# A change to a kernel

A Trainium2 kernel in Tile. Each change is traced through the code before it is run; then its result is given, and at the end why.

## The inputs

From the reference program:

~~~python
D_MODEL = 2048
BATCH = 1
SEQ = 256
DEPTH = 2
HEAD_DIM = 128
H_FOX = 6
H_DSA = 6
H_MEM = 4
D_FOX = H_FOX * HEAD_DIM
D_DSA = H_DSA * HEAD_DIM
D_MEMG = H_MEM * HEAD_DIM
D_MIX = D_FOX + D_DSA + D_MEMG
IDX_HEADS = 16
IDX_DIM = 64
INDEX_TOPK = 256
N_MEM = 256
Q_BLOCK = 128
ROPE_THETA = 10000.0
LN_EPS = 1e-5
ALPHA = (2 * DEPTH) ** 0.25
BETA = (8 * DEPTH) ** -0.25
NEG = -1e30
SPLITS = (
    D_FOX, D_FOX, D_FOX, D_FOX, H_FOX,
    D_DSA, D_DSA, D_DSA, D_DSA,
    IDX_HEADS * IDX_DIM, IDX_DIM, IDX_HEADS,
    D_MEMG, D_MEMG,
)
N_IN = sum(SPLITS)
DEPTH_2 = 1
N_ATTN_HEADS = 8
ATTN_WIDTH = N_ATTN_HEADS * HEAD_DIM
CONV_CHANNELS = D_MODEL - ATTN_WIDTH
CONV_GROUPS = 8
MIX_WIDTH = ATTN_WIDTH + CONV_CHANNELS
IN_COLS = 3 * ATTN_WIDTH + 2 * CONV_CHANNELS
MOBA_BLOCK = 256
MOBA_TOPK = 3
Q_CHUNK = 64
CONV_WIDTH = 31
D_FF = 4 * D_MODEL
RMS_EPS = 1e-6
_drawn_inputs = setup_inputs
def setup_inputs(seed=0):
    out = dict(first_inputs(seed))
    for name, value in second_inputs(seed + 1).items():
        if name != "x":
            out[name + "_2"] = value
    return out
def setup_inputs(seed=0):
    import zlib
    import numpy as np
    out = dict(_drawn_inputs(seed))
    spreads = {}
    factors = {'mem': 3.115,
     'w_mem_kv': 3.066,
     'g_mix_pre_2': 3.09,
     'b_glu_2': 3.892,
     'ln_conv_g_2': 40.175,
     'ln_conv_b_2': 37.521,
     'g_mix_post_2': 10.23,
     'g_ffn_pre_2': 35.426,
     'g_ffn_post_2': 56.217,
     'b_dw_2': 6.479}
    for name, (base, spread) in spreads.items():
        noise = np.random.default_rng([zlib.crc32(name.encode()), seed]).standard_normal(out[name].shape)
        drawn = base * np.exp(spread * noise) if base else spread * noise
        out[name] = __import__('jax').numpy.asarray(drawn.astype(out[name].dtype))
    for name, factor in factors.items():
        out[name] = (out[name] * factor).astype(out[name].dtype)
    return out
~~~

## The kernel

This version passes the check below. Parts that the changes do not touch are left out, as marked.

~~~python
import math
from contextlib import ExitStack
import numpy as np
import concourse.bass as bass
import concourse.tile as tile
from concourse import mybir
from concourse._compat import with_exitstack
F32 = mybir.dt.float32
F32R = mybir.dt.float32r
AF = mybir.ActivationFunctionType
ALU = mybir.AluOpType
AX = mybir.AxisListType
P = 128
S = 256
D = 2048
KT = 16
HD = 128
ALPHA = 4.0 ** 0.25
# ... lines 19 to 24 stand in the diff
def hybrid_then_conformer(
    ctx, tc, x_tok, x_t, mem_t, w_small, w_in, w_kv, w_out, b_fg, ln_g, ln_b,
    w_in2, w_out2, w_ff1, w_ff2, b_glu, g_pre, g_post, g_fpre, g_fpost,
    cvec, consts, out,
):
    nc = tc.nc
    V, A, T, SY = nc.vector, nc.scalar, nc.tensor, nc.sync
    one = ctx.enter_context(tc.tile_pool(name="one", bufs=1))
    pool = ctx.enter_context(tc.tile_pool(name="work", bufs=2))
    psum = ctx.enter_context(tc.tile_pool(name="psum", bufs=2, space=bass.MemoryType.PSUM))
    def sb(tag, shape, bufs, dt=F32):
        return pool.tile(shape, dt, name=tag, tag=tag, bufs=bufs)
    def ps(tag, bufs):
        return psum.tile([P, 512], F32, name=tag, tag=tag, bufs=bufs)
    def mm_ps():
        return ps("mm", 4)
    def sc_ps():
        return ps("sc", 2)
    def tp_ps():
        return ps("tp", 2)
    cst = one.tile([P, CN], F32, name="cst")
    mask = cst[:, 0:384]
    dist = cst[:, 384:768]
    ident = cst[:, 768:896]
    tri = cst[:, 896:1024]
    cos128 = cst[:, 1024:1152].rearrange("p (t d) -> p t d", t=2)
    sin128 = cst[:, 1152:1280].rearrange("p (t d) -> p t d", t=2)
    cos64 = cst[:, 1280:1344].rearrange("p (t d) -> p t d", t=2)
    sin64 = cst[:, 1344:1408].rearrange("p (t d) -> p t d", t=2)
    ones = cst[:, 1408:1536]
    RNG = ((0, 128), (128, 384))
    background = []
    def run_background(n):
        for _ in range(n):
            if background:
                background.pop(0)()
# ... lines 61 to 95 stand in the diff
            T.transpose(pt[:, j * P:(j + 1) * P], src[:, j * P:(j + 1) * P], ident)
        return pt
    def to_split(src, grp, t):
        pt = transpose4(src)
        hi, lo = grp
        ts = slice(t * P, (t + 1) * P)
        v = pt.rearrange("p (k c) -> p k c", k=4)
        A.copy(hi[:, :, ts], v)
# ... lines 104 to 119 stand in the diff
        dv = dst.rearrange("p (h two d) -> p h two d", h=nh, two=2)
        x1, x2 = sv[:, :, 0, :], sv[:, :, 1, :]
        shp = [P, nh, half]
        cb = cos[:, t:t + 1, :].to_broadcast(shp)
        sbc = sin[:, t:t + 1, :].to_broadcast(shp)
        a = sb("rt", [P, 256], 4)
        b = sb("rt", [P, 256], 4)
        av = a[:, :nh * half].rearrange("p (h d) -> p h d", h=nh)
        bv = b[:, :nh * half].rearrange("p (h d) -> p h d", h=nh)
        V.tensor_tensor(av, x1, cb, op=ALU.mult)
        V.tensor_tensor(bv, x2, sbc, op=ALU.mult)
        V.tensor_tensor(dv[:, :, 0, :], av, bv, op=ALU.subtract)
        c = sb("rt", [P, 256], 4)
        d = sb("rt", [P, 256], 4)
        cv = c[:, :nh * half].rearrange("p (h d) -> p h d", h=nh)
        dv2 = d[:, :nh * half].rearrange("p (h d) -> p h d", h=nh)
        V.tensor_tensor(cv, x2, cb, op=ALU.mult)
        V.tensor_tensor(dv2, x1, sbc, op=ALU.mult)
        V.tensor_tensor(dv[:, :, 1, :], cv, dv2, op=ALU.add)
    def attention(qT, kT, v, bias, causal, emit):
        sp = sc_ps()
        if causal:
            rng = RNG
            T.matmul(sp[:, 0:128], qT[:, 0:128], kT[:, 0:128], start=True, stop=True)
            T.matmul(sp[:, 128:384], qT[:, 128:256], kT, start=True, stop=True)
# ... lines 145 to 152 stand in the diff
            s = sb("s", [P, 384], 3)
            bias(s, sp)
        nmx = sb("nmx", [P, 2], 3)
        p = sb("p", [P, 512], 2)
        for t in range(2):
            a, b = rng[t]
            V.tensor_reduce(nmx[:, t:t + 1], s[:, a:b], AX.X, ALU.max, negate=True)
            A.activation(p[:, a:b], s[:, a:b], AF.Exp, bias=nmx[:, t:t + 1])
        nb = 3 if causal else 4
        pt = transpose4(p, nb)
        pT = sb("pT", [P, 512], 2)
        A.copy(pT[:, :nb * P], pt[:, :nb * P])
        po = tp_ps()
        blocks = ((0,), (1, 2)) if causal else ((0, 1), (2, 3))
        for t in range(2):
            bl = blocks[t]
            for i, j in enumerate(bl):
                T.matmul(po[:, t * 256:t * 256 + 129], pT[:, j * P:(j + 1) * P], v[:, i, :],
                         start=(i == 0), stop=(i == len(bl) - 1))
        pv = po.rearrange("p (t c) -> p t c", t=2)
        rec = sb("rec", [P, 2], 3)
# ... lines 174 to 226 stand in the diff
        iw = sb("iw", [P, 2, 16], 1)
# ... lines 228 to 241 stand in the diff
            e = sb("fl", [P, 2, 6], 8)
            A.activation(e, na, AF.Exp)
            u = sb("fl", [P, 2, 6], 8)
            V.tensor_scalar(u, e, 1.0, None, op0=ALU.add)
            ln = sb("fl", [P, 2, 6], 8)
            A.activation(ln, u, AF.Ln)
            r = sb("fl", [P, 2, 6], 8)
            V.reciprocal(r, u)
            V.tensor_scalar(u, u, 1.0, None, op0=ALU.subtract)
            V.tensor_tensor(e, e, u, op=ALU.subtract)
            V.tensor_tensor(e, e, r, op=ALU.mult)
            V.tensor_tensor(ln, ln, e, op=ALU.add)
            V.tensor_scalar(z, z, 0.0, None, op0=ALU.min)
            V.tensor_tensor(z, z, ln, op=ALU.subtract)
            cp = tp_ps()
            T.matmul(cp[:, 0:6], tri, z[:, 0, :], start=True, stop=True)
            T.matmul(cp[:, 8:14], ones, z[:, 0, :], start=True, stop=False)
# ... lines 259 to 461 stand in the diff
    def conv_group(g):
        acc = sb("rt", [P, S], 4)
        def tap(i):
            def f():
                src = hT[:, g, i:i + S]
                if i == 0:
                    V.tensor_scalar(acc, src, cv[:, g, 0:1], cv[:, g, TAPS:TAPS + 1],
                                    op0=ALU.mult, op1=ALU.add)
                else:
                    V.scalar_tensor_tensor(acc, src, cv[:, g, i:i + 1], acc, op0=ALU.mult, op1=ALU.add)
            return f
        for i in range(TAPS):
            background.append(tap(i))
        def back():
            pt = tp_ps()
            for t in range(2):
                T.transpose(pt[:, t * P:(t + 1) * P], acc[:, t * P:(t + 1) * P], ident)
            for t in range(2):
# ... lines 480 to 548 stand in the diff
                g = i * 4 + c
# ... lines 550 to 617 stand in the diff
        w = w[:, cols]
    k, n = w.shape
    return np.ascontiguousarray(w.reshape(k // P, P, n // 512, 512).transpose(2, 1, 0, 3))
def _constants():
    q = np.arange(P)[:, None]
    m0 = np.arange(128)[None, :] <= q
    m1 = np.arange(256)[None, :] <= q + 128
    causal = np.concatenate([m0, m1], 1)
    mask = np.where(causal, 0.0, NEG)
    d = np.concatenate([np.arange(128)[None, :] - q, np.arange(256)[None, :] - (q + 128)], 1)
    dist = np.where(causal, d, -1e33)
    ident = np.eye(P)
    tri = (np.arange(P)[:, None] <= np.arange(P)[None, :]).astype(np.float32)
    def rope(half):
        inv = np.float32(10000.0) ** (-np.arange(half, dtype=np.float32) / np.float32(half))
        ang = np.arange(S, dtype=np.float32)[:, None] * inv.astype(np.float32)[None, :]
        lay = lambda a: a.reshape(2, P, half).transpose(1, 0, 2).reshape(P, 2 * half)
        return lay(np.cos(ang)), lay(np.sin(ang))
    c128, s128 = rope(64)
    c64, s64 = rope(32)
    return np.concatenate(
        [mask, dist, ident, tri, c128, s128, c64, s64, np.ones((P, P))], 1).astype(np.float32)
def _layout(inp):
    f = {k: np.asarray(v) for k, v in inp.items()}
    off = np.cumsum([0, 768, 768, 768, 768, 6, 768, 768, 768, 768, 1024, 64, 16, 512, 512])
# ... lines 643 to 650 stand in the diff
    w_in = f["w_in"]
    a = np.arange
    uc = cat([cat([3072 + 256 * j + a(256), 4096 + 256 * j + a(256)]) for j in range(4)])
    qkv = cat([cat([b * 1024 + 512 * j + a(512) for b in range(3)]) for j in range(2)])
    gcol = uc - 3072
    per = lambda v: np.ascontiguousarray(v.reshape(-1, 8, P).transpose(2, 1, 0))
    cvec = cat([per(f["w_dw_2"][0]), per(f["b_dw_2"]), per(f["ln_conv_g_2"]), per(f["ln_conv_b_2"])], 2)
    ff2 = f["w_ff2_2"][0].reshape(4, D, D)
    return [
        tok(f["x"]), tr(f["x"]), tr(f["mem"]),
        np.stack([w_in[l][:, small].reshape(KT, P, 86).transpose(1, 0, 2) for l in range(2)]),
        np.stack([_chunks(w_in[l], cols) for l in range(2)]),
        np.stack([_chunks(f["w_mem_kv"][l]) for l in range(2)]),
        np.stack([_chunks(f["w_out"][l]) for l in range(2)]),
        np.ascontiguousarray(np.broadcast_to(f["b_forget"][None], (P, 2, 6))),
        f["ln_gain"], f["ln_bias"],
        _chunks(f["w_in_2"][0], cat([uc, qkv])),
# ... lines 668 to 672 left out
        cvec, _constants(),
    ]
def kernel(**inputs):
# ... lines 676 to 679 left out
    for i, a in enumerate(_layout(inputs)):
# ... lines 681 to 683 left out
        args.append(nc.dram_tensor(name, a.shape, mybir.dt.from_np(a.dtype), kind="ExternalInput").ap())
    args.append(nc.dram_tensor("out_0_dram", (P, 2, D), F32, kind="ExternalOutput").ap())
# ... lines 686 to 689 left out
    return np.ascontiguousarray(got.transpose(1, 0, 2)).reshape(1, S, D)
~~~

## The check

Each version is built for the chip and then run in the instruction-level simulator with its race detector on. The run must end, and the outputs must be finite and agree with the reference within bounds. A version can fail by a data race, a semaphore race, a deadlock, NaN or inf, wrong values, a read of memory that it has not written, or a refusal by the build. The simulator fills memory that was never written with NaN and refuses most reads of bytes that still belong to an earlier tile. Tile gives a tile its slot at its first write; tiles of one tag take their slots in the order in which the code first writes them, while other ready work may be reordered; a deadlock over slots is found when the kernel is built.

## Change 1, to the kernel above

~~~diff
--- before.py
+++ after.py
@@ -19,6 +19,9 @@
 NEG = -1e30
 KS = 2
 NSUB = KT // KS
+HP = 300
+NW = 3
+NKB = 10
 TAPS = 31
 CN = 1536
 @with_exitstack
@@ -61,35 +64,77 @@
     def split(src, hi, lo):
         A.copy(hi, src)
         V.tensor_tensor(lo, src, hi.bitcast(F32), op=ALU.subtract)
-    def load_t(src):
-        gs = []
-        for g in range(4):
-            raw = sb("raw", [P, 4, S], 4)
-            SY.dma_start(raw, src[:, g * 4:(g + 1) * 4, :])
-            hi = sb("xs", [P, 4, S], 8, F32R)
-            lo = sb("xs", [P, 4, S], 8, F32R)
+    def load_group(src, g, tag, bufs):
+        raw = sb("raw", [P, 4, S], 4)
+        SY.dma_start(raw, src[:, g * 4:(g + 1) * 4, :])
+        grp = new_group(tag, bufs)
+        with tc.high_priority(HP):
+            split(raw, *grp)
+        return grp
+    def load_t(src, tag, bufs):
+        return [load_group(src, g, tag, bufs) for g in range(4)]
+    def load_w(w, s, tags):
+        raw = sb("raw", [P, KS, 512], 4)
+        SY.dma_start(raw, w[:, s * KS:(s + 1) * KS, :])
+        (ht, hn), (lt, ln) = tags
+        hi = sb(ht, [P, KS, 512], hn, F32R)
+        lo = sb(lt, [P, KS, 512], ln, F32R)
+        with tc.high_priority(HP):
             split(raw, hi, lo)
-            gs.append((hi, lo))
-        return gs
-    def proj(xg, w, n, done, per_sub=0):
+        return hi, lo
+    W_TAGS = (("whi", NW), ("wlo", NW))
+    X_TAGS = (("xs", 8), ("xs", 8))
+    K_TAGS = (("kb", NKB), ("kb", NKB))
+    LAST = [X_TAGS] * 4 + [K_TAGS] + [W_TAGS] * 3
+    FIRST = [K_TAGS] * 5 + [W_TAGS] * 3
+    def products(o, xs, t, k, hi, lo):
+        xh, xl = xs
+        ts = slice(t * P, (t + 1) * P)
+        T.matmul(o, xh[:, k % 4, ts], hi, start=(k == 0), stop=False)
+        T.matmul(o, xh[:, k % 4, ts], lo, start=False, stop=False)
+        T.matmul(o, xl[:, k % 4, ts], hi, start=False, stop=(k == KT - 1))
+    def proj(xg, w, done, per_sub=0, fetch=None):
         pss = [mm_ps(), mm_ps()]
         for s in range(NSUB):
-            raw = sb("raw", [P, KS, 512], 4)
-            SY.dma_start(raw[:, :, :n], w[:, s * KS:(s + 1) * KS, :])
-            hi = sb("whi", [P, KS, 512], 3, F32R)
-            lo = sb("wlo", [P, KS, 512], 3, F32R)
-            split(raw[:, :, :n], hi[:, :, :n], lo[:, :, :n])
+            if fetch is not None and s % 2 == 0:
+                xg.append(fetch(s // 2))
+            hi, lo = load_w(w, s, W_TAGS)
             for kk in range(KS):
                 k = s * KS + kk
-                xh, xl = xg[k // 4]
                 for t in range(2):
-                    o = pss[t][:, :n]
-                    ts = slice(t * P, (t + 1) * P)
-                    T.matmul(o, xh[:, k % 4, ts], hi[:, kk, :n], start=(k == 0), stop=False)
-                    T.matmul(o, xh[:, k % 4, ts], lo[:, kk, :n], start=False, stop=False)
-                    T.matmul(o, xl[:, k % 4, ts], hi[:, kk, :n], start=False, stop=(k == KT - 1))
+                    products(pss[t], xg[k // 4], t, k, hi[:, kk, :], lo[:, kk, :])
             run_background(per_sub)
-        done(pss)
+        for t in range(2):
+            done(t, pss[t])
+    def proj_by_tile(xg, w, done, tags, before=None):
+        ws = [load_w(w, s, tags[s]) for s in range(NSUB)]
+        for t in range(2):
+            if before is not None:
+                before(t)
+            o = mm_ps()
+            for k in range(KT):
+                hi, lo = ws[k // KS]
+                products(o, xg[k // 4], t, k, hi[:, k % KS, :], lo[:, k % KS, :])
+            done(t, o)
+    def proj_small(xg, w, n, done):
+        ws = []
+        for s in range(2):
+            raw = sb("raw", [P, 8, 128], 4)
+            SY.dma_start(raw[:, :, :n], w[:, s * 8:(s + 1) * 8, :])
+            hi = sb("whi", [P, 8, 128], NW, F32R)
+            lo = sb("wlo", [P, 8, 128], NW, F32R)
+            with tc.high_priority(HP):
+                split(raw[:, :, :n], hi[:, :, :n], lo[:, :, :n])
+            ws.append((hi, lo))
+        o = mm_ps()[:n, 0:S]
+        for k in range(KT):
+            hi, lo = ws[k // 8]
+            xh, xl = xg[k // 4]
+            wh, wl = hi[:, k % 8, :n], lo[:, k % 8, :n]
+            T.matmul(o, wh, xh[:, k % 4, :], start=(k == 0), stop=False)
+            T.matmul(o, wh, xl[:, k % 4, :], start=False, stop=False)
+            T.matmul(o, wl, xh[:, k % 4, :], start=False, stop=(k == KT - 1))
+        done(o)
     def transpose4(src, n=4):
         pt = tp_ps()
         for j in range(n):
@@ -104,16 +149,17 @@
         V.tensor_tensor(lo[:, :, ts], v, hi[:, :, ts].bitcast(F32), op=ALU.subtract)
     def new_group(tag, bufs):
         return (sb(tag, [P, 4, S], bufs, F32R), sb(tag, [P, 4, S], bufs, F32R))
-    NKB = 10
     def head_tiles(src_tok, dst, t, scales):
         pt = transpose4(src_tok)
         v = pt.rearrange("p (k c) -> p k c", k=4)
         ts = slice(t * P, (t + 1) * P)
-        for lo_, hi_, sc_ in scales:
-            if sc_ is None:
-                A.copy(dst[:, lo_:hi_, ts], v[:, lo_:hi_, :])
+        for a, b, sc in scales:
+            if sc is None:
+                A.copy(dst[:, a:b, ts], v[:, a:b, :])
             else:
-                A.mul(dst[:, lo_:hi_, ts], v[:, lo_:hi_, :], sc_)
+                A.mul(dst[:, a:b, ts], v[:, a:b, :], sc)
+    def kb_tile():
+        return sb("kb", [P, 4, S], NKB)
     SCALE = HD ** -0.5
     def rope(src, dst, cos, sin, t, nh, half):
         sv = src.rearrange("p (h two d) -> p h two d", h=nh, two=2)
@@ -145,8 +191,7 @@
         else:
             rng = ((0, 256), (256, 512))
             for t in range(2):
-                T.matmul(sp[:, t * 256:(t + 1) * 256], qT[:, t * P:(t + 1) * P], kT,
-                         start=True, stop=True)
+                T.matmul(sp[:, t * 256:(t + 1) * 256], qT[:, t * P:(t + 1) * P], kT, start=True, stop=True)
         if bias is None:
             s = sp
         else:
@@ -174,53 +219,51 @@
         V.reciprocal(rec, pv[:, :, 128])
         for t in range(2):
             emit(t, pv[:, t, 0:128], rec[:, t:t + 1])
-    def v_tile(chunk_ps):
+    def v_tile():
         vt = sb("v", [P, 2, 4, 129], 4)
         V.memset(vt[:, :, :, 128:129], 1.0)
-        for t in range(2):
-            A.copy(vt[:, t, :, 0:128], chunk_ps[t].rearrange("p (h d) -> p h d", h=4))
-        return vt
+        def fill(t, ps_):
+            A.copy(vt[:, t, :, 0:128], ps_.rearrange("p (h d) -> p h d", h=4))
+        return vt, fill
     def row512(src):
-        g = sb("gb", [P, 512], 3)
+        g = sb("gb", [P, 512], 2)
         SY.dma_start(g, src.to_broadcast([P, 512]))
         return g
     def rstd_of(v, n):
-        s = sb("sm", [P, 2], 8)
+        s = sb("sm", [P, n], 8)
         A.activation(s, v, AF.Sqrt)
-        r = sb("sm", [P, 2], 8)
+        r = sb("sm", [P, n], 8)
         V.reciprocal(r, s)
-        u = sb("sm", [P, 2], 8)
+        u = sb("sm", [P, n], 8)
         V.tensor_tensor(u, r, r, op=ALU.mult)
         V.tensor_tensor(u, u, v, op=ALU.mult)
         V.tensor_scalar(u, u, -0.5, 1.5, op0=ALU.mult, op1=ALU.add)
-        r2 = sb("sm", [P, 2], 8)
+        r2 = sb("sm", [P, n], 8)
         V.tensor_tensor(r2, r, u, op=ALU.mult)
         return r2
-    xg = load_t(mem_t)
-    memg = xg
-    SY.dma_start(cst, consts)
     x = one.tile([P, 2, D], F32, name="x")
-    SY.dma_start(x, x_tok)
     cv = one.tile([P, 8, TAPS + 3], F32, name="cv")
-    SY.dma_start(cv, cvec)
     bfg = one.tile([P, 2, 6], F32, name="bfg")
-    SY.dma_start(bfg, b_fg)
-    def mem_proj(l, mg):
-        res = {}
-        def kdone(pss):
-            mk = sb("kb", [P, 4, S], NKB)
-            for t in range(2):
-                tok = sb("tok", [P, 512], 4)
-                A.copy(tok, pss[t])
-                head_tiles(tok, mk, t, ((0, 4, None),))
-            res["k"] = mk
-        def vdone(pss):
-            res["v"] = v_tile(pss)
-        proj(mg, w_kv[l, 0], 512, kdone)
-        proj(mg, w_kv[l, 1], 512, vdone)
-        return res
+    def qk_done(grp, scales, roped=False):
+        def f(t, pss):
+            tok = sb("tok", [P, 512], 4)
+            if roped:
+                rope(pss, tok, cos128, sin128, t, 4, 64)
+            else:
+                A.copy(tok, pss)
+            head_tiles(tok, grp, t, scales)
+        return f
+    def mem_proj(l, first):
+        mk = kb_tile()
+        mv, fill = v_tile()
+        mg = []
+        proj(mg, w_kv[l, 0], qk_done(mk, ((0, 4, None),)),
+             fetch=lambda g: load_group(mem_t, g, *(("xs", 8) if first else ("kb", NKB))))
+        if first:
+            SY.dma_start(cst, consts)
+        proj(mg, w_kv[l, 1], fill)
+        return mk, mv
     def hybrid(l, xg, mem):
-        idx = {}
         score = sb("score", [P, 384], 1)
         biasd = sb("biasd", [P, 384], 1)
         c = sb("c", [P, 2, 6], 1)
@@ -228,14 +271,19 @@
         ikT = sb("ikT", [P, S], 1)
         def small_done(pss):
             z = sb("fl", [P, 2, 6], 8)
+            raw = sb("tok", [P, 512], 4)
+            A.copy(raw[0:86, 0:S], pss[0:86, 0:S])
             for t in range(2):
+                ts = slice(t * P, (t + 1) * P)
+                pt = tp_ps()
+                T.transpose(pt[:, 0:86], raw[0:86, ts], ident[0:86, 0:86])
                 ik = sb("tok", [P, 512], 4)
-                rope(pss[t][:, 0:64], ik[:, 0:64], cos64, sin64, t, 1, 32)
+                rope(pt[:, 0:64], ik[:, 0:64], cos64, sin64, t, 1, 32)
                 V.tensor_copy(ik[:, 64:128], ik[:, 0:64])
-                pt = transpose4(ik, 1)
-                A.copy(ikT[:, t * P:(t + 1) * P], pt[:, 0:P])
-                V.tensor_scalar(iw[:, t, :], pss[t][:, 64:80], 0.03125, None, op0=ALU.mult)
-                V.tensor_tensor(z[:, t, :], pss[t][:, 80:86], bfg[:, l, :], op=ALU.add)
+                V.tensor_scalar(iw[:, t, :], pt[:, 64:80], 0.03125, None, op0=ALU.mult)
+                V.tensor_tensor(z[:, t, :], pt[:, 80:86], bfg[:, l, :], op=ALU.add)
+                pt2 = transpose4(ik, 1)
+                A.copy(ikT[:, ts], pt2[:, 0:P])
             na = sb("fl", [P, 2, 6], 8)
             V.tensor_scalar(na, z, -1.0, None, op0=ALU.mult)
             V.tensor_tensor(na, na, z, op=ALU.min)
@@ -259,203 +307,173 @@
             T.matmul(cp[:, 8:14], tri, z[:, 1, :], start=False, stop=True)
             for t in range(2):
                 V.tensor_copy(c[:, t, :], cp[:, t * 8:t * 8 + 6])
-        proj(xg, w_small[l], 86, small_done)
-        def iq_done(j):
-            def f(pss):
-                qt = sb("kb", [P, 4, S], NKB)
+        proj_small(xg, w_small[l], 86, small_done)
+        V.tensor_copy(score, mask)
+        def index_scores(j, qt):
+            for h in range(8):
+                hh = j * 8 + h
+                rows = slice((h % 2) * 64, (h % 2) * 64 + 64)
+                sp = sc_ps()
+                q = qt[rows, h // 2, :]
+                T.matmul(sp[:, 0:128], q[:, 0:128], ikT[rows, 0:128], start=True, stop=True)
+                T.matmul(sp[:, 128:384], q[:, 128:256], ikT[rows, :], start=True, stop=True)
+                rl = sb("s", [P, 384], 3)
+                A.activation(rl, sp[:, 0:384], AF.Relu)
                 for t in range(2):
-                    tok = sb("tok", [P, 512], 4)
-                    rope(pss[t], tok, cos64, sin64, t, 8, 32)
-                    head_tiles(tok, qt, t, ((0, 4, None),))
-                if j == 0:
-                    V.tensor_copy(score, mask)
-                for h in range(8):
-                    hh = j * 8 + h
-                    r0 = (h % 2) * 64
-                    sp = sc_ps()
-                    q = qt[r0:r0 + 64, h // 2, :]
-                    T.matmul(sp[:, 0:128], q[:, 0:128], ikT[r0:r0 + 64, 0:128], start=True, stop=True)
-                    T.matmul(sp[:, 128:384], q[:, 128:256], ikT[r0:r0 + 64, :], start=True, stop=True)
-                    rl = sb("s", [P, 384], 3)
-                    A.activation(rl, sp[:, 0:384], AF.Relu)
-                    for t in range(2):
-                        a, b = RNG[t]
-                        V.scalar_tensor_tensor(score[:, a:b], rl[:, a:b], iw[:, t, hh:hh + 1],
-                                               score[:, a:b], op0=ALU.mult, op1=ALU.add)
-                if j == 1:
-                    for t in range(2):
-                        a, b = RNG[t]
-                        for _ in range(8):
-                            m8 = sb("m8", [P, 8], 2)
-                            V.max(m8, score[:, a:b])
-                            V.match_replace(score[:, a:b], m8, score[:, a:b], -3e38)
-                    V.tensor_scalar(biasd, score, -2e38, NEG, op0=ALU.is_gt, op1=ALU.mult)
-                    V.tensor_tensor(biasd, biasd, mask, op=ALU.add)
-            return f
+                    a, b = RNG[t]
+                    V.scalar_tensor_tensor(score[:, a:b], rl[:, a:b], iw[:, t, hh:hh + 1],
+                                           score[:, a:b], op0=ALU.mult, op1=ALU.add)
+        def select():
+            for t in range(2):
+                a, b = RNG[t]
+                for _ in range(8):
+                    m8 = sb("m8", [P, 8], 2)
+                    V.max(m8, score[:, a:b])
+                    V.match_replace(score[:, a:b], m8, score[:, a:b], -3e38)
+            V.tensor_scalar(biasd, score, -2e38, NEG, op0=ALU.is_gt, op1=ALU.mult)
+            V.tensor_tensor(biasd, biasd, mask, op=ALU.add)
         for j in range(2):
-            proj(xg, w_in[l, j], 512, iq_done(j))
+            qt = kb_tile()
+            def iq_done(t, pss, qt=qt):
+                tok = sb("tok", [P, 512], 4)
+                rope(pss, tok, cos64, sin64, t, 8, 32)
+                head_tiles(tok, qt, t, ((0, 4, None),))
+            proj(xg, w_in[l, j], iq_done)
+            index_scores(j, qt)
+        select()
         o = sb("big", [P, 2, D], 1)
         def store_o(col):
             def emit(t, pv, rec):
                 V.tensor_scalar(o[:, t, col:col + 128], pv, rec, None, op0=ALU.mult)
             return emit
-        dqk = {}
-        def qk_done(store, j, roped):
-            mixed = j == 2
-            sc = ((0, 2, SCALE), (2, 4, None)) if mixed else ((0, 4, SCALE if j == 0 else None),)
-            def f(pss):
-                kb = sb("kb", [P, 4, S], NKB)
-                for t in range(2):
-                    tok = sb("tok", [P, 512], 4)
-                    if roped:
-                        rope(pss[t], tok, cos128, sin128, t, 4, 64)
-                    else:
-                        A.copy(tok, pss[t])
-                    head_tiles(tok, kb, t, sc)
-                store[j] = kb
-            return f
+        mq = kb_tile()
+        proj(xg, w_in[l, 2], qk_done(mq, ((0, 4, SCALE),)))
+        for h in range(4):
+            attention(mq[:, h, :], mem[0][:, h, :], mem[1][:, :, h, :], None, False, store_o(1536 + h * 128))
+        QK = (((0, 4, SCALE),), ((0, 4, None),), ((0, 2, SCALE), (2, 4, None)))
         def q_of(st, h):
             return st[0][:, h, :] if h < 4 else st[2][:, h - 4, :]
         def k_of(st, h):
             return st[1][:, h, :] if h < 4 else st[2][:, h - 2, :]
+        dqk = [kb_tile() for _ in range(3)]
         for j in range(3):
-            proj(xg, w_in[l, 2 + j], 512, qk_done(dqk, j, True))
-        vt = {}
-        def dsa_heads(hs):
-            for h in hs:
-                def bias(s, sp):
-                    V.tensor_tensor(s, sp[:, 0:384], biasd, op=ALU.add)
-                attention(q_of(dqk, h), k_of(dqk, h), vt[h // 4][:, :, h % 4, :], bias, True,
-                          store_o(768 + h * 128))
-        def dv_done(j):
-            def f(pss):
-                vt[j] = v_tile(pss)
-                dsa_heads(range(4) if j == 0 else range(4, 6))
-            return f
-        for j in range(2):
-            proj(xg, w_in[l, 5 + j], 512, dv_done(j))
-        def fv_done(pss):
-            vt[2] = v_tile(pss)
-        proj(xg, w_in[l, 7], 512, fv_done)
-        fqk = {}
-        def fv(h):
-            return vt[1][:, :, 2 + h, :] if h < 2 else vt[2][:, :, h - 2, :]
-        def fox_heads(hs):
-            for h in hs:
-                cp = tp_ps()
+            proj(xg, w_in[l, 3 + j], qk_done(dqk[j], QK[j], True))
+        def dsa_head(h, v):
+            def bias(s, sp):
+                V.tensor_tensor(s, sp[:, 0:384], biasd, op=ALU.add)
+            attention(q_of(dqk, h), k_of(dqk, h), v, bias, True, store_o(768 + h * 128))
+        vt = [None] * 3
+        for j in range(3):
+            vt[j], fill = v_tile()
+            proj(xg, w_in[l, 6 + j], fill)
+            if j < 2:
+                for h in range(4 * j, min(4 * j + 4, 6)):
+                    dsa_head(h, vt[j][:, :, h % 4, :])
+        def fox_head(h):
+            v = vt[1][:, :, 2 + h, :] if h < 2 else vt[2][:, :, h - 2, :]
+            cp = tp_ps()
+            for t in range(2):
+                T.matmul(cp[:, t * P:(t + 1) * P], c[:, t, h:h + 1].to_broadcast([P, P]), ident,
+                         start=True, stop=True)
+            nck = sb("nck", [P, 384], 2)
+            V.tensor_tensor(nck[:, 0:128], mask[:, 0:128], cp[:, 0:128], op=ALU.subtract)
+            V.tensor_tensor(nck[:, 128:384], mask[:, 128:384], cp[:, 0:256], op=ALU.subtract)
+            def bias(s, sp):
                 for t in range(2):
-                    T.matmul(cp[:, t * P:(t + 1) * P], c[:, t, h:h + 1].to_broadcast([P, P]), ident,
-                             start=True, stop=True)
-                nck = sb("nck", [P, 384], 2)
-                V.tensor_tensor(nck[:, 0:128], mask[:, 0:128], cp[:, 0:128], op=ALU.subtract)
-                V.tensor_tensor(nck[:, 128:384], mask[:, 128:384], cp[:, 0:256], op=ALU.subtract)
-                def bias(s, sp):
-                    for t in range(2):
-                        a, b = RNG[t]
-                        V.scalar_tensor_tensor(s[:, a:b], nck[:, a:b], c[:, t, h:h + 1], sp[:, a:b],
-                                               op0=ALU.add, op1=ALU.add)
-                attention(q_of(fqk, h), k_of(fqk, h), fv(h), bias, True, store_o(h * 128))
+                    a, b = RNG[t]
+                    V.scalar_tensor_tensor(s[:, a:b], nck[:, a:b], c[:, t, h:h + 1], sp[:, a:b],
+                                           op0=ALU.add, op1=ALU.add)
+            attention(q_of(fqk, h), k_of(fqk, h), v, bias, True, store_o(h * 128))
+        fqk = [kb_tile() for _ in range(3)]
         for j in range(3):
-            inner = qk_done(fqk, j, False)
-            def f(pss, inner=inner, j=j):
-                inner(pss)
-                if j == 1:
-                    fox_heads(range(4))
-                if j == 2:
-                    fox_heads(range(4, 6))
-            proj(xg, w_in[l, 8 + j], 512, f)
-        def mq_done(pss):
-            kb = sb("kb", [P, 4, S], NKB)
-            for t in range(2):
+            proj(xg, w_in[l, 9 + j], qk_done(fqk[j], QK[j]))
+            for h in ((), range(4), range(4, 6))[j]:
+                fox_head(h)
+        yg = []
+        for j in range(4):
+            grp = new_group("kb", NKB)
+            def gate_done(t, pss, j=j, grp=grp):
                 tok = sb("tok", [P, 512], 4)
-                A.copy(tok, pss[t])
-                head_tiles(tok, kb, t, ((0, 4, SCALE),))
-            for h in range(4):
-                attention(kb[:, h, :], mem["k"][:, h, :], mem["v"][:, :, h, :], None, False,
-                          store_o(1536 + h * 128))
-        proj(xg, w_in[l, 11], 512, mq_done)
-        yg = []
-        def gate_done(j):
-            def f(pss):
-                grp = new_group("kb", NKB)
-                for t in range(2):
-                    tok = sb("tok", [P, 512], 4)
-                    A.activation(tok, pss[t], AF.Silu)
-                    V.tensor_tensor(tok, tok, o[:, t, j * 512:(j + 1) * 512], op=ALU.mult)
-                    to_split(tok, grp, t)
-                yg.append(grp)
-            return f
-        for j in range(4):
-            proj(xg, w_in[l, 12 + j], 512, gate_done(j))
+                A.activation(tok, pss, AF.Silu)
+                V.tensor_tensor(tok, tok, o[:, t, j * 512:(j + 1) * 512], op=ALU.mult)
+                to_split(tok, grp, t)
+            proj(xg, w_in[l, 12 + j], gate_done)
+            yg.append(grp)
+        gain = sb("big", [P, 2, D], 1)
+        SY.dma_start(gain[:, 0, :], ln_g[l:l + 1, :].to_broadcast([P, D]))
+        SY.dma_start(gain[:, 1, :], ln_b[l:l + 1, :].to_broadcast([P, D]))
         st = sb("st", [P, 2, 4, 6], 1)
         def out_done(n):
-            def f(pss):
-                for t in range(2):
-                    z = x[:, t, n * 512:(n + 1) * 512]
-                    V.scalar_tensor_tensor(z, z, ALPHA, pss[t], op0=ALU.mult, op1=ALU.add)
-                    V.bn_stats(st[:, t, n, :], z)
+            def f(t, pss):
+                z = x[:, t, n * 512:(n + 1) * 512]
+                V.scalar_tensor_tensor(z, z, ALPHA, pss, op0=ALU.mult, op1=ALU.add)
+                V.bn_stats(st[:, t, n, :], z)
+                if n == 3:
+                    norm(t)
             return f
-        for n in range(4):
-            proj(yg, w_out[l, n], 512, out_done(n))
-        mv = sb("mv", [P, 2, 2], 1)
-        for t in range(2):
-            V.bn_aggr(mv[:, t, :], st[:, t, :, :])
-        ve = sb("sm", [P, 2], 8)
-        V.tensor_scalar(ve, mv[:, :, 1], 1e-5, None, op0=ALU.add)
-        rs = rstd_of(ve, 2)
-        groups = []
-        for n in range(4):
-            g = row512(ln_g[l:l + 1, n * 512:(n + 1) * 512])
-            b = row512(ln_b[l:l + 1, n * 512:(n + 1) * 512])
-            if l == 0:
-                grp = new_group("xs", 8)
-                groups.append(grp)
-            for t in range(2):
-                z = x[:, t, n * 512:(n + 1) * 512]
-                V.scalar_tensor_tensor(z, z, mv[:, t, 0:1], g, op0=ALU.subtract, op1=ALU.mult)
-                V.scalar_tensor_tensor(z, z, rs[:, t:t + 1], b, op0=ALU.mult, op1=ALU.add)
-                if l == 0:
-                    to_split(z, grp, t)
-        return groups
-    def rms_scale(ss):
-        v = sb("sm", [P, 2], 8)
-        V.tensor_reduce(v, ss, AX.X, ALU.add)
+        def norm(t):
+            mv = sb("mv", [P, 2], 2)
+            V.bn_aggr(mv, st[:, t, :, :])
+            ve = sb("sm", [P, 1], 8)
+            V.tensor_scalar(ve, mv[:, 1:2], 1e-5, None, op0=ALU.add)
+            rs = rstd_of(ve, 1)
+            for n in range(4):
+                sl = slice(n * 512, (n + 1) * 512)
+                z = x[:, t, sl]
+                V.scalar_tensor_tensor(z, z, mv[:, 0:1], gain[:, 0, sl], op0=ALU.subtract, op1=ALU.mult)
+                V.scalar_tensor_tensor(z, z, rs, gain[:, 1, sl], op0=ALU.mult, op1=ALU.add)
+                after(t, n)
+        for n in range(3):
+            proj(yg, w_out[l, n], out_done(n))
+        if l == 0:
+            groups = [new_group("xs", 8) for _ in range(4)]
+            def after(t, n):
+                to_split(x[:, t, n * 512:(n + 1) * 512], groups[n], t)
+            proj(yg, w_out[l, 3], out_done(3))
+            return groups
+        pre = Rms(g_pre)
+        after = pre.piece
+        proj_by_tile(yg, w_out[l, 3], out_done(3), LAST)
+        return pre.groups
+    class Rms:
+        def __init__(self, gain):
+            self.gain = [sb("v", [P, 1024], 4) for _ in range(2)]
+            for i in range(2):
+                SY.dma_start(self.gain[i], gain[:, i * 1024:(i + 1) * 1024].to_broadcast([P, 1024]))
+            self.groups = [None] * 4
+            self.ss = sb("ss", [P, 2, 4], 2)
+        def piece(self, t, n):
+            sq_piece(self.ss, x[:, t, n * 512:(n + 1) * 512], t, n)
+            if n == 3:
+                self.finish(t)
+        def finish(self, t):
+            rs = rms_scale(self.ss, t)
+            for n in range(4):
+                if t == 0:
+                    self.groups[n] = new_group("xs", 8)
+                f = sb("tok", [P, 512], 4)
+                V.scalar_tensor_tensor(f, x[:, t, n * 512:(n + 1) * 512], rs,
+                                       self.gain[n // 2][:, n % 2 * 512:n % 2 * 512 + 512],
+                                       op0=ALU.mult, op1=ALU.mult)
+                to_split(f, self.groups[n], t)
+    def rms_scale(ss, t):
+        v = sb("sm", [P, 1], 8)
+        V.tensor_reduce(v, ss[:, t, :], AX.X, ALU.add)
         V.tensor_scalar(v, v, 1.0 / D, 1e-6, op0=ALU.mult, op1=ALU.add)
-        return rstd_of(v, 2)
+        return rstd_of(v, 1)
     def sq_piece(ss, src, t, n):
         j = sb("tok", [P, 512], 4)
         A.activation(j, src, AF.Square, accum_out=ss[:, t, n:n + 1])
-    def rms_pre(gain):
-        ss = sb("ss", [P, 2, 4], 2)
-        for n in range(4):
-            for t in range(2):
-                sq_piece(ss, x[:, t, n * 512:(n + 1) * 512], t, n)
-        rs = rms_scale(ss)
-        groups = []
-        for n in range(4):
-            g = row512(gain[:, n * 512:(n + 1) * 512])
-            grp = new_group("xs", 8)
-            for t in range(2):
-                f = sb("tok", [P, 512], 4)
-                V.scalar_tensor_tensor(f, x[:, t, n * 512:(n + 1) * 512], rs[:, t:t + 1], g,
-                                       op0=ALU.mult, op1=ALU.mult)
-                to_split(f, grp, t)
-            groups.append(grp)
-        return groups
-    m0 = mem_proj(0, memg)
-    xg = load_t(x_t)
+    m0 = mem_proj(0, True)
+    SY.dma_start(bfg, b_fg)
+    xg = load_t(x_t, "xs", 8)
+    SY.dma_start(x, x_tok)
+    SY.dma_start(cv, cvec)
     xg = hybrid(0, xg, m0)
-    memg = []
-    for g in range(4):
-        raw = sb("raw", [P, 4, S], 4)
-        SY.dma_start(raw, mem_t[:, g * 4:(g + 1) * 4, :])
-        grp = new_group("kb", NKB)
-        split(raw, *grp)
-        memg.append(grp)
-    m1 = mem_proj(1, memg)
-    hybrid(1, xg, m1)
-    ag = rms_pre(g_pre)
+    m1 = mem_proj(1, False)
+    ag = hybrid(1, xg, m1)
     NP = 30
+    QK2 = (((0, 4, SCALE),), ((0, 4, None),))
     hT = sb("big", [P, 8, NP + S], 1)
     V.memset(hT[:, :, 0:NP], 0.0)
     ct = [sb("v", [P, 1024], 4) for _ in range(2)]
@@ -480,69 +498,55 @@
                 A.copy(ct[t][:, g * P:(g + 1) * P], pt[:, t * P:(t + 1) * P])
         background.append(back)
     def u_done(j):
-        def f(pss):
-            gb = row512(b_glu[:, j * 512:(j + 1) * 512])
-            pt = tp_ps()
-            for t in range(2):
-                u = sb("tok", [P, 512], 4)
-                V.tensor_tensor(u, pss[t], gb, op=ALU.add)
-                A.activation(u[:, 256:512], u[:, 256:512], AF.Sigmoid)
-                V.tensor_tensor(u[:, 0:256], u[:, 0:256], u[:, 256:512], op=ALU.mult)
-                for c in range(2):
-                    T.transpose(pt[:, (c * 2 + t) * P:(c * 2 + t + 1) * P], u[:, c * P:(c + 1) * P], ident)
-            A.copy(hT[:, 2 * j:2 * j + 2, NP:NP + S], pt.rearrange("p (c t) -> p c t", c=2))
-            conv_group(2 * j)
-            conv_group(2 * j + 1)
+        gb = row512(b_glu[:, j * 512:(j + 1) * 512])
+        def f(t, pss):
+            u = sb("tok", [P, 512], 4)
+            V.tensor_tensor(u, pss, gb, op=ALU.add)
+            A.activation(u[:, 256:512], u[:, 256:512], AF.Sigmoid)
+            V.tensor_tensor(u[:, 0:256], u[:, 0:256], u[:, 256:512], op=ALU.mult)
+            pt = transpose4(u, 2)
+            A.copy(hT[:, 2 * j:2 * j + 2, NP + t * P:NP + (t + 1) * P],
+                   pt[:, 0:256].rearrange("p (c t) -> p c t", c=2))
+            if t == 1:
+                conv_group(2 * j)
+                conv_group(2 * j + 1)
         return f
-    for j in range(4):
-        proj(ag, w_in2[j], 512, u_done(j), per_sub=4)
-    qs, ks, yg = {}, {}, []
-    def qk2_done(store, j, sc):
-        def f(pss):
-            kb = sb("kb", [P, 4, S], NKB)
-            for t in range(2):
-                tok = sb("tok", [P, 512], 4)
-                A.copy(tok, pss[t])
-                head_tiles(tok, kb, t, ((0, 4, sc),))
-            store[j] = kb
-        return f
-    def v2_done(j):
-        def f(pss):
-            vt = v_tile(pss)
-            grp = new_group("kb", NKB)
-            y = [sb("tok", [P, 512], 4) for _ in range(2)]
-            for h in range(4):
-                hh = j * 4 + h
-                slope = 2.0 ** (-8.0 * (hh + 1) / 8)
-                def bias(s, sp):
-                    V.scalar_tensor_tensor(s, dist, slope, sp[:, 0:384], op0=ALU.mult, op1=ALU.add)
-                def emit(t, pv, rec):
-                    V.tensor_scalar(y[t][:, h * P:(h + 1) * P], pv, rec, None, op0=ALU.mult)
-                attention(qs[j][:, h, :], ks[j][:, h, :], vt[:, :, h, :], bias, True, emit)
-            for t in range(2):
-                to_split(y[t], grp, t)
-            yg.append(grp)
-        return f
+    proj_by_tile(ag, w_in2[0], u_done(0), FIRST)
+    for j in range(1, 4):
+        proj(ag, w_in2[j], u_done(j), per_sub=4)
+    yg = []
     for j in range(2):
-        proj(ag, w_in2[4 + 3 * j], 512, qk2_done(qs, j, SCALE), per_sub=4)
-        proj(ag, w_in2[5 + 3 * j], 512, qk2_done(ks, j, None), per_sub=4)
-        proj(ag, w_in2[6 + 3 * j], 512, v2_done(j), per_sub=4)
+        qs, ks = kb_tile(), kb_tile()
+        proj(ag, w_in2[4 + 3 * j], qk_done(qs, QK2[0]), per_sub=4)
+        proj(ag, w_in2[5 + 3 * j], qk_done(ks, QK2[1]), per_sub=4)
+        vt, fill = v_tile()
+        proj(ag, w_in2[6 + 3 * j], fill, per_sub=4)
+        grp = new_group("kb", NKB)
+        y = [sb("tok", [P, 512], 4) for _ in range(2)]
+        for h in range(4):
+            slope = 2.0 ** (-8.0 * (j * 4 + h + 1) / 8)
+            def bias(s, sp):
+                V.scalar_tensor_tensor(s, dist, slope, sp[:, 0:384], op0=ALU.mult, op1=ALU.add)
+            def emit(t, pv, rec):
+                V.tensor_scalar(y[t][:, h * P:(h + 1) * P], pv, rec, None, op0=ALU.mult)
+            attention(qs[:, h, :], ks[:, h, :], vt[:, :, h, :], bias, True, emit)
+        for t in range(2):
+            to_split(y[t], grp, t)
+        yg.append(grp)
     run_background(len(background))
     st = sb("st", [P, 2, 4, 6], 1)
-    mv = sb("mv", [P, 2, 2], 1)
+    cg = [new_group("kb", NKB) for _ in range(2)]
     for t in range(2):
         for i in range(2):
             V.bn_stats(st[:, t, i, :], ct[t][:, i * 512:(i + 1) * 512])
-        V.bn_aggr(mv[:, t, :], st[:, t, 0:2, :])
-    ve = sb("sm", [P, 2], 8)
-    V.tensor_scalar(ve, mv[:, :, 1], 1e-5, None, op0=ALU.add)
-    rs = rstd_of(ve, 2)
-    for i in range(2):
-        grp = new_group("kb", NKB)
-        for t in range(2):
+        mv = sb("mv", [P, 2], 2)
+        V.bn_aggr(mv, st[:, t, 0:2, :])
+        ve = sb("sm", [P, 1], 8)
+        V.tensor_scalar(ve, mv[:, 1:2], 1e-5, None, op0=ALU.add)
+        rs = rstd_of(ve, 1)
+        for i in range(2):
             z = sb("tok", [P, 512], 4)
-            V.tensor_scalar(z, ct[t][:, i * 512:(i + 1) * 512], mv[:, t, 0:1], rs[:, t:t + 1],
-                            op0=ALU.subtract, op1=ALU.mult)
+            V.tensor_scalar(z, ct[t][:, i * 512:(i + 1) * 512], mv[:, 0:1], rs, op0=ALU.subtract, op1=ALU.mult)
             pt = transpose4(z)
             y = sb("tok", [P, 512], 4)
             for c in range(4):
@@ -550,68 +554,71 @@
                 A.activation(y[:, c * P:(c + 1) * P], pt[:, c * P:(c + 1) * P], AF.Silu,
                              scale=cv[:, g, TAPS + 1:TAPS + 2], bias=cv[:, g, TAPS + 2:TAPS + 3])
             ts = slice(t * P, (t + 1) * P)
-            yv = y.rearrange("p (k c) -> p k c", k=4)
-            split(yv, grp[0][:, :, ts], grp[1][:, :, ts])
-        yg.append(grp)
-    def add_normed(src, gain_rows, run):
-        ss = sb("ss", [P, 2, 4], 2)
-        run(ss)
-        return rms_scale(ss)
+            split(y.rearrange("p (k c) -> p k c", k=4), cg[i][0][:, :, ts], cg[i][1][:, :, ts])
+    yg += cg
     mg = sb("big", [P, 2, D], 1)
     ss = sb("ss", [P, 2, 4], 2)
     def out2_done(n):
-        def f(pss):
-            g = row512(g_post[:, n * 512:(n + 1) * 512])
-            for t in range(2):
-                sq_piece(ss, pss[t], t, n)
-                V.tensor_tensor(mg[:, t, n * 512:(n + 1) * 512], pss[t], g, op=ALU.mult)
+        g = row512(g_post[:, n * 512:(n + 1) * 512])
+        def f(t, pss):
+            sq_piece(ss, pss, t, n)
+            V.tensor_tensor(mg[:, t, n * 512:(n + 1) * 512], pss, g, op=ALU.mult)
+            if n == 3:
+                rs = rms_scale(ss, t)
+                for m in range(4):
+                    z = x[:, t, m * 512:(m + 1) * 512]
+                    V.scalar_tensor_tensor(z, mg[:, t, m * 512:(m + 1) * 512], rs, z,
+                                           op0=ALU.mult, op1=ALU.add)
+                    ffn.piece(t, m)
         return f
-    for n in range(4):
-        proj(yg, w_out2[n], 512, out2_done(n))
-    rs = rms_scale(ss)
-    for n in range(4):
-        for t in range(2):
-            z = x[:, t, n * 512:(n + 1) * 512]
-            V.scalar_tensor_tensor(z, mg[:, t, n * 512:(n + 1) * 512], rs[:, t:t + 1], z,
-                                   op0=ALU.mult, op1=ALU.add)
-    fg = rms_pre(g_fpre)
+    for n in range(3):
+        proj(yg, w_out2[n], out2_done(n))
+    ffn = Rms(g_fpre)
+    proj_by_tile(yg, w_out2[3], out2_done(3), LAST)
+    fg = ffn.groups
     acc = sb("big", [P, 2, D], 1)
-    ss = sb("ss", [P, 2, 4], 2)
+    fss = sb("ss", [P, 2, 4], 2)
     for r in range(4):
         hg = []
-        def ff1_done(pss):
+        for j in range(4):
             grp = new_group("kb", NKB)
-            for t in range(2):
+            def ff1_done(t, pss):
                 tok = sb("tok", [P, 512], 4)
-                A.activation(tok, pss[t], AF.Relu)
+                A.activation(tok, pss, AF.Relu)
                 V.tensor_tensor(tok, tok, tok, op=ALU.mult)
                 to_split(tok, grp, t)
+            if r == 0 and j == 0:
+                proj_by_tile(fg, w_ff1[0], ff1_done, FIRST)
+            else:
+                proj(fg, w_ff1[r * 4 + j], ff1_done)
             hg.append(grp)
-        for j in range(4):
-            proj(fg, w_ff1[r * 4 + j], 512, ff1_done)
         def ff2_done(n):
-            def f(pss):
+            if r == 3:
+                g = row512(g_fpost[:, n * 512:(n + 1) * 512])
+            def f(t, pss):
+                a = acc[:, t, n * 512:(n + 1) * 512]
+                if r == 0:
+                    A.copy(a, pss)
+                else:
+                    V.tensor_tensor(a, a, pss, op=ALU.add)
                 if r == 3:
-                    g = row512(g_fpost[:, n * 512:(n + 1) * 512])
-                for t in range(2):
-                    a = acc[:, t, n * 512:(n + 1) * 512]
-                    if r == 0:
-                        A.copy(a, pss[t])
-                    else:
-                        V.tensor_tensor(a, a, pss[t], op=ALU.add)
-                    if r == 3:
-                        sq_piece(ss, a, t, n)
-                        V.tensor_tensor(a, a, g, op=ALU.mult)
+                    sq_piece(fss, a, t, n)
+                    V.tensor_tensor(a, a, g, op=ALU.mult)
+                    if n == 3:
+                        finish(t)
             return f
+        def finish(t):
+            rs = rms_scale(fss, t)
+            for m in range(4):
+                z = x[:, t, m * 512:(m + 1) * 512]
+                V.scalar_tensor_tensor(z, acc[:, t, m * 512:(m + 1) * 512], rs, z,
+                                       op0=ALU.mult, op1=ALU.add)
+                SY.dma_start(out[:, t, m * 512:(m + 1) * 512], z)
         for n in range(4):
-            proj(hg, w_ff2[r, n], 512, ff2_done(n))
-    rs = rms_scale(ss)
-    for n in range(4):
-        for t in range(2):
-            z = x[:, t, n * 512:(n + 1) * 512]
-            V.scalar_tensor_tensor(z, acc[:, t, n * 512:(n + 1) * 512], rs[:, t:t + 1], z,
-                                   op0=ALU.mult, op1=ALU.add)
-            SY.dma_start(out[:, t, n * 512:(n + 1) * 512], z)
+            if r == 3 and n == 3:
+                proj_by_tile(hg, w_ff2[r, n], ff2_done(n), LAST)
+            else:
+                proj(hg, w_ff2[r, n], ff2_done(n))
 def _chunks(w, cols=None):
     w = np.asarray(w)
     if cols is not None:
@@ -643,8 +650,8 @@
     fq, fk, fv, fgt, fl, dq, dk, dv, dg, iq, ik, iw, mq, mg = [
         np.arange(off[i], off[i + 1]) for i in range(14)]
     cat = np.concatenate
-    cols = cat([iq, dq[:512], dk[:512], dq[512:], dk[512:], dv, fv,
-                fq[:512], fk[:512], fq[512:], fk[512:], mq, fgt, dg, mg])
+    cols = cat([iq, mq, dq[:512], dk[:512], dq[512:], dk[512:], dv, fv,
+                fq[:512], fk[:512], fq[512:], fk[512:], fgt, dg, mg])
     small = cat([ik, iw, fl])
     tok = lambda a: np.ascontiguousarray(a[0].reshape(2, P, D).transpose(1, 0, 2))
     tr = lambda a: np.ascontiguousarray(a[0].T.reshape(KT, P, S).transpose(1, 0, 2))
~~~

### Trace

1. Hunks in order.
 - Constants HP, NW and NKB are added.
 - `load_group`, `load_w`, `proj_by_tile` and `proj_small` are new. They touch tags raw (4), xs (8), kb (10), whi/wlo (3) and PSUM mm (4).
 - `head_tiles` gets new variable names, and `kb_tile` is added.
 - `v_tile` now memsets the ones column first and returns `fill`. `row512` drops to 2 buffers, and `rstd_of` is sized by n.
 - The start-up loads are reordered: cst, x, cv and bfg change position, and `mem_proj(l, first)` now owns the cst load.
 - `small_done` transposes an 86-row result.
 - The index, DSA, FoX and memory heads are reordered, with `cols` changed to match.
 - LayerNorm is done per token tile with `gain` in tag big. Class `Rms` keeps its gains in tag v.
 - The conformer half, out2, ff1, ff2 and the stores become per-tile callbacks.

2. `proj`, first trip. With `fetch`, s=0,2,4,6 append groups 0..3. k = 2s+kk reads `xg[k // 4]`: s=0 reads group 0, s=2 (k=4,5) group 1, s=7 (k=14,15) group 3. Each index exists before its use. xs takes exactly 8 slots.

3. `proj_small`: is the orientation right? The stationary operand `wh` is [128, n=86] and the moving operand [128, 256], so the output is `mm_ps()[:n, 0:S]`, 86 partitions by 256. The three split products are hh, hl and lh, start at k=0 and stop at k=15. `small_done` copies rows 0:86, then transposes [86,128] with `ident[0:86, 0:86]` into [128,86]. Columns 0:64, 64:80 and 80:86 match `small = cat([ik, iw, fl])`.

4. `cols`: iq is chunks 0,1; mq is 2; dq/dk are 3,4,5; dv then fv (1536 columns) are 6,7,8; fq/fk are 9,10,11; the gates start at 12. The code uses `w_in[l, 2]`, `3 + j`, `6 + j`, `9 + j` and `12 + j`. All agree.

5. Slots in `proj_by_tile` with LAST: xs holds 8 weight tiles, kb holds 2 beside the 8 of yg (10 in all), and whi/wlo hold 3 each. Can `Rms.finish(0)` block? Its first write to a new xs group needs a slot freed by the t=1 products. Those products need only a mm bank, and 4 exist. The transposes of `finish(0)` fill at most 2 tp banks and then wait, while the t=1 matmuls are ready work that may go ahead. They free xs, so no cycle forms.

6. FIRST takes 10 kb. Before ff1, hg's first group is written in `done(0)`, after all ten. It waits for the t=1 matmuls, which again depend on nothing blocked. `w_in2[0]` has no kb output. In `mem_proj(1, False)`, 8 fetched tiles plus mk make 9 of 10.

7. Tag v: mv and three vt make 4 in `hybrid`; later two ct plus the current vt fit, and the ffn gains follow after ct is dead. Tag big: o, then `gain` after the last gate, then hT, mg and acc, each written after the former's last read in code order. `after` is bound before `proj(..., w_out[l, 3])`, and `Rms` is bound before `hybrid` is called.

8. The moved loads. Earlier code issued `SY.dma_start(cst, consts)` straight after `load_t(mem_t)` and before any projection. That line is removed, so every reader of cst needs a check. The first call is now `m0 = mem_proj(0, True)`. Its body runs:
 `mk = kb_tile()`, `mv, fill = v_tile()`, then
 `proj(mg, w_kv[l, 0], qk_done(mk, ((0, 4, None),)), fetch=...)`, and only then
 `if first: SY.dma_start(cst, consts)`.

9. Does the first `proj` touch cst before it returns? Its weight and memory loads do not. But it ends with `for t in range(2): done(t, pss[t])`, executed inside the call. `done` is `qk_done`'s `f` with roped False: `A.copy(tok, pss)`, then `head_tiles(tok, grp, t, scales)`. That calls `transpose4(src_tok)`, which issues four `T.transpose(pt[...], src[...], ident)`. `ident` is `cst[:, 768:896]`.

10. Is there any other writer of those bytes? cst comes from `one.tile([P, CN], F32, name="cst")`, and the only printed write is the DMA in step 8. Lines 61 to 95 of the first listing are shown by the diff to be split, load and proj code, with no write to cst. The start-up of the function, lines 19 to 24, is constants and the decorator.

11. Could scheduling rescue it? Dependencies follow code order: the transposes for t=0 and t=1 (eight in all) come first, the DMA second. The later DMA is a write after a read, so it is held behind the transposes rather than ahead of them. No edge makes the transposes wait for data. `high_priority` covers only splits. So `ident` is read in the state the memory was left, never written, and with no earlier write to the tile at all.

12. Could the result instead be a race or NaN first? The read-then-write pair is ordered by the tracker, so it is no race. The bytes would be NaN in the simulator, but the read of them is itself the first event.

13. The other moved loads: bfg is loaded before `hybrid(0)`, x and cv after `load_t` and before `hybrid`. Their first readers (`small_done`, `out_done`, `tap`) come later. These are sound, as are mask, cos64 and the rest of cst, all read after the DMA. Only the identity in the first memory K projection is early.

14. Weighing: the slot arrangements hold, and the layout and index changes agree. One fault is certain on every schedule, the transposes of memory keys with `ident` before cst has been loaded. The forecast is a refused read of unwritten memory near the kernel's start.

Verdict before the run: it reads memory that it has not written, or goes out of bounds (chance of passing: 4 in 100).

### Result

The version read memory that it had not written, or went out of bounds.

~~~text
RuntimeError: Attempt to read data for sbuf tensor cst_64 (id: 6) accessed memory that's uninitialized
~~~

## Trying a fix

Steps 8 to 11 found this fault: the message's `cst_64` is the tile `cst`, whose `ident` slice the first projection's `head_tiles` transposes read. A repair must trace the load before `done`; placing it in the last `fetch` still leaves all four memory-group loads ahead of it.

~~~diff
--- before.py
+++ after.py
@@ -258,8 +258,10 @@
         mv, fill = v_tile()
         mg = []
-        proj(mg, w_kv[l, 0], qk_done(mk, ((0, 4, None),)),
-             fetch=lambda g: load_group(mem_t, g, *(("xs", 8) if first else ("kb", NKB))))
-        if first:
-            SY.dma_start(cst, consts)
+        def fetch(g):
+            grp = load_group(mem_t, g, *(("xs", 8) if first else ("kb", NKB)))
+            if first and g == 3:
+                SY.dma_start(cst, consts)
+            return grp
+        proj(mg, w_kv[l, 0], qk_done(mk, ((0, 4, None),)), fetch=fetch)
         proj(mg, w_kv[l, 1], fill)
         return mk, mv
~~~

`fetch(3)` runs at s=6, inside `proj` and before either `done`, so the transposes of `ident` now depend on the DMA that writes `cst`. The load happens once, only for `first`, and takes no rotating slot. Group order and tile counts stay as they were: xs 8, then kb 8 plus `mk`. The main risk is a later value or slot fault that the early stop hid, though the column order and slot counts agree in the printed code. Chance of passing: 88 in 100.

The patched version passed the check.

The run confirms that the load now precedes the transposes that use `ident`; the patched version was not run on a chip. It is a cure: the reads depend on the write. It gives up a little of the change, since `consts` now stands ahead of the weight loads of s = 6 and 7 in code order. The load could also stand directly before the first `proj` in `mem_proj`, behind no memory group.

## Why change 1 failed

A read waits only for writes that precede it in code order, so a tile's load has to stand before its first reader; a later load is ordered behind that reader instead. The rule comes from the code and the refused read. Before the change, the load stood before any projection. A chip would be harmed too (not run): the Trainium skill's TensorE page gives a transpose as `in.T @ identity`, so unloaded bytes as the identity would spoil the memory keys `mk` of layer 0.

The trace in hindsight. The forecast was right, and by the real cause. Steps 8, 9 and 11 decided it and hold. Recounted: four transposes per token tile, eight in all; `fetch` at s = 0, 2, 4 and 6; 9 of 10 kb slots in `mem_proj(1, False)`. The run only shows that the read was refused as uninitialized. The patched version's pass supports steps 5, 6, 7 and 13 on slots and the other moved loads, and steps 3 and 4 on layout.

To carry over. When a load is moved below a call that takes a callback, follow the callback through its helpers for readers of that tile, including an identity used by a transpose, and check that the load stands before the first of them in code order.
